# Token-overflow branch moved from the expert loop to the end of the kernel, the last expert group's second output half accumulated in PSUM on top of x2, and router and w_out preparation moved between engines

A Trainium2 kernel in Tile, reviewed for correctness before it was run.

## The reference

~~~python
import jax, jax.numpy as jnp
from jax import lax
import numpy as np
D_MODEL = 1024
BATCH = 1
SEQ = 512
DEPTH = 1
HEAD_DIM = 64
MOBA_HEADS = 8
MOBA_BLOCK = 256
MOBA_TOPK = 3
DSA_HEADS = 8
DSA_MAX_TOPK = 256
IDX_HEADS = 8
IDX_DIM = 64
N_GROUPS = 4
EXPERTS_PER_GROUP = 8
N_EXPERTS = N_GROUPS * EXPERTS_PER_GROUP
EXPERT_TOPK = 2
EXPERT_FF = 512
DISPATCH_BLOCK = 256
Q_CHUNK = 128
ROPE_THETA = 10000.0
RMS_EPS = 1e-6
NEG = -1e30
MOBA_WIDTH = MOBA_HEADS * HEAD_DIM
DSA_WIDTH = DSA_HEADS * HEAD_DIM
IDX_SCALE = (IDX_HEADS * IDX_DIM) ** -0.5
IN_SIZES = (MOBA_WIDTH,) * 3 + (DSA_WIDTH,) * 3 + (IDX_HEADS * IDX_DIM, IDX_DIM, IDX_HEADS, D_MODEL, D_MODEL)
IN_COLS = sum(IN_SIZES)
SPLIT_POINTS = tuple(int(v) for v in np.cumsum(IN_SIZES)[:-1])
kernel_name = "hybrid_moba_dsa_hier_moe_block"
def rms_norm(x, g):
    xf = x.astype(jnp.float32)
    y = xf * lax.rsqrt(jnp.mean(xf * xf, axis=-1, keepdims=True) + RMS_EPS)
    return (y * g.astype(jnp.float32)).astype(x.dtype)
def rope(x):
    s, d = x.shape[1], x.shape[-1]
    inv = jnp.power(ROPE_THETA, -jnp.arange(0, d, 2, dtype=jnp.float32) / d)
    ang = jnp.arange(s, dtype=jnp.float32)[:, None] * inv[None, :]
    ang = ang.reshape((s,) + (1,) * (x.ndim - 3) + (d // 2,))
    cos, sin = jnp.cos(ang), jnp.sin(ang)
    x1, x2 = jnp.split(x.astype(jnp.float32), 2, axis=-1)
    return jnp.concatenate([x1 * cos - x2 * sin, x1 * sin + x2 * cos], axis=-1).astype(x.dtype)
def masked_softmax(scores, mask):
    return jax.nn.softmax(jnp.where(mask, scores.astype(jnp.float32), NEG), axis=-1)
def moba_attend(q, k, v):
    h, s, d = q.shape
    nb = -(-s // MOBA_BLOCK)
    pad = nb * MOBA_BLOCK - s
    kb = jnp.pad(k, ((0, 0), (0, pad), (0, 0))).reshape(h, nb, MOBA_BLOCK, d)
    vb = jnp.pad(v, ((0, 0), (0, pad), (0, 0))).reshape(h, nb, MOBA_BLOCK, d)
    n_sel = max(1, min(MOBA_TOPK, nb - 1))
    own = jnp.arange(s) // MOBA_BLOCK
    k_mean = jnp.mean(kb.astype(jnp.float32), axis=2)
    gate = jnp.einsum('hsd,hnd->hsn', q.astype(jnp.float32), k_mean)
    past = jnp.arange(nb)[None, :] < own[:, None]
    gate = jnp.where(past[None], gate, NEG)
    _, sel = lax.top_k(gate, n_sel)
    sel_ok = sel < own[None, :, None]
    n_chunks = s // Q_CHUNK
    qc = q.reshape(h, n_chunks, Q_CHUNK, d).transpose(1, 0, 2, 3)
    selc = sel.reshape(h, n_chunks, Q_CHUNK, n_sel).transpose(1, 0, 2, 3)
    okc = sel_ok.reshape(h, n_chunks, Q_CHUNK, n_sel).transpose(1, 0, 2, 3)
    scale = d ** -0.5
    head_ix = jnp.arange(h)[:, None, None]
    def one_chunk(args):
        qi, si, oki, c = args
        q_pos = c * Q_CHUNK + jnp.arange(Q_CHUNK)
        blk = (c * Q_CHUNK) // MOBA_BLOCK
        k_sel = kb[head_ix, si]
        v_sel = vb[head_ix, si]
        k_own = lax.dynamic_index_in_dim(kb, blk, axis=1, keepdims=False)
        v_own = lax.dynamic_index_in_dim(vb, blk, axis=1, keepdims=False)
        s_sel = jnp.einsum('hqd,hqnkd->hqnk', qi, k_sel).reshape(h, Q_CHUNK, n_sel * MOBA_BLOCK) * scale
        s_own = jnp.einsum('hqd,hkd->hqk', qi, k_own) * scale
        m_sel = jnp.broadcast_to(oki[..., None], oki.shape + (MOBA_BLOCK,)).reshape(h, Q_CHUNK, n_sel * MOBA_BLOCK)
        k_pos = blk * MOBA_BLOCK + jnp.arange(MOBA_BLOCK)
        m_own = jnp.broadcast_to((k_pos[None, :] <= q_pos[:, None])[None], (h, Q_CHUNK, MOBA_BLOCK))
        p = masked_softmax(jnp.concatenate([s_sel, s_own], axis=-1),
                           jnp.concatenate([m_sel, m_own], axis=-1)).astype(v.dtype)
        p_sel = p[..., :n_sel * MOBA_BLOCK].reshape(h, Q_CHUNK, n_sel, MOBA_BLOCK)
        p_own = p[..., n_sel * MOBA_BLOCK:]
        return (jnp.einsum('hqnk,hqnkd->hqd', p_sel, v_sel)
                + jnp.einsum('hqk,hkd->hqd', p_own, v_own))
    out = lax.map(one_chunk, (qc, selc, okc, jnp.arange(n_chunks)))
    return out.transpose(1, 0, 2, 3).reshape(h, s, d)
def dsa_attend(q, k, v, q_idx, k_idx, w_idx):
    h, s, d = q.shape
    top = min(DSA_MAX_TOPK, s // 4)
    n_chunks = s // Q_CHUNK
    qc = q.reshape(h, n_chunks, Q_CHUNK, d).transpose(1, 0, 2, 3)
    qic = q_idx.reshape(n_chunks, Q_CHUNK, IDX_HEADS, IDX_DIM)
    wic = w_idx.reshape(n_chunks, Q_CHUNK, IDX_HEADS)
    k_pos = jnp.arange(s)
    kf = k_idx.astype(jnp.float32)
    scale = d ** -0.5
    def one_chunk(args):
        qi, qii, wi, c = args
        q_pos = c * Q_CHUNK + jnp.arange(Q_CHUNK)
        logits = jnp.einsum('qhd,sd->qhs', qii.astype(jnp.float32), kf)
        score = jnp.einsum('qh,qhs->qs', wi.astype(jnp.float32), jax.nn.relu(logits))
        score = jnp.where(k_pos[None, :] <= q_pos[:, None], score, NEG)
        _, idx = lax.top_k(score, top)
        ok = idx <= q_pos[:, None]
        k_sel = k[:, idx]
        v_sel = v[:, idx]
        sc = jnp.einsum('hqd,hqkd->hqk', qi, k_sel) * scale
        p = masked_softmax(sc, ok[None]).astype(v.dtype)
        return jnp.einsum('hqk,hqkd->hqd', p, v_sel)
    out = lax.map(one_chunk, (qc, qic, wic, jnp.arange(n_chunks)))
    return out.transpose(1, 0, 2, 3).reshape(h, s, d)
def hier_moe(h, w_group, b_group, w_expert, b_expert, w1, w3, w2):
    b, s, d = h.shape
    t = b * s
    xt = h.reshape(t, d)
    g_logit = (xt @ w_group + b_group).astype(jnp.float32)
    g_prob = jax.nn.softmax(g_logit, axis=-1)
    g_sel = jnp.argmax(g_logit, axis=-1)
    g_w = jnp.take_along_axis(g_prob, g_sel[:, None], axis=1)
    e_logit = (xt @ w_expert + b_expert).astype(jnp.float32).reshape(t, N_GROUPS, EXPERTS_PER_GROUP)
    e_logit = jnp.take_along_axis(e_logit, g_sel[:, None, None], axis=1)[:, 0]
    top_p, top_i = lax.top_k(jax.nn.softmax(e_logit, axis=-1), EXPERT_TOPK)
    gate = g_w * top_p / jnp.sum(top_p, axis=-1, keepdims=True)
    expert = g_sel[:, None] * EXPERTS_PER_GROUP + top_i
    n_asg = t * EXPERT_TOPK
    e_flat = expert.reshape(-1)
    order = jnp.argsort(e_flat)
    e_sorted = e_flat[order]
    tok_sorted = order // EXPERT_TOPK
    gate_sorted = gate.reshape(-1)[order].astype(h.dtype)
    counts = jnp.bincount(e_flat, length=N_EXPERTS)
    padded = (counts + DISPATCH_BLOCK - 1) // DISPATCH_BLOCK * DISPATCH_BLOCK
    ends = jnp.cumsum(padded)
    starts_pad = ends - padded
    starts = jnp.cumsum(counts) - counts
    dest = starts_pad[e_sorted] + jnp.arange(n_asg) - starts[e_sorted]
    n_blocks = -(-n_asg // DISPATCH_BLOCK) + N_EXPERTS
    xs = jnp.zeros((n_blocks * DISPATCH_BLOCK, d), h.dtype).at[dest].set(xt[tok_sorted])
    block_expert = jnp.minimum(
        jnp.searchsorted(ends, jnp.arange(n_blocks) * DISPATCH_BLOCK, side='right'), N_EXPERTS - 1)
    def expert_block(args):
        xb, e = args
        hid = jax.nn.silu(xb @ w1[e]) * (xb @ w3[e])
        return hid @ w2[e]
    ys = lax.map(expert_block, (xs.reshape(n_blocks, DISPATCH_BLOCK, d), block_expert)).reshape(-1, d)
    out = jax.ops.segment_sum(ys[dest] * gate_sorted[:, None], tok_sorted, num_segments=t)
    return out.reshape(b, s, d)
def hybrid_layer(x, g_mix, w_in, w_proj_a, w_proj_b, w_out, g_ffn,
                 w_group, b_group, w_expert, b_expert, w1, w3, w2):
    b, s, _ = x.shape
    h = rms_norm(x, g_mix)
    qa, ka, va, qb, kb, vb, qi, ki, wi, ga, gb = jnp.split(h @ w_in, SPLIT_POINTS, axis=-1)
    def heads(t, n):
        return t.reshape(b, s, n, HEAD_DIM)
    qa = rope(heads(qa, MOBA_HEADS)).transpose(0, 2, 1, 3)
    ka = rope(heads(ka, MOBA_HEADS)).transpose(0, 2, 1, 3)
    va = heads(va, MOBA_HEADS).transpose(0, 2, 1, 3)
    qb = rope(heads(qb, DSA_HEADS)).transpose(0, 2, 1, 3)
    kb = rope(heads(kb, DSA_HEADS)).transpose(0, 2, 1, 3)
    vb = heads(vb, DSA_HEADS).transpose(0, 2, 1, 3)
    qi = rope(qi.reshape(b, s, IDX_HEADS, IDX_DIM))
    ki = rope(ki)
    wi = wi * IDX_SCALE
    o_a = lax.map(lambda a: moba_attend(*a), (qa, ka, va))
    o_b = lax.map(lambda a: dsa_attend(*a), (qb, kb, vb, qi, ki, wi))
    o_a = o_a.transpose(0, 2, 1, 3).reshape(b, s, MOBA_WIDTH)
    o_b = o_b.transpose(0, 2, 1, 3).reshape(b, s, DSA_WIDTH)
    mixed = jax.nn.sigmoid(ga) * (o_a @ w_proj_a) + jax.nn.sigmoid(gb) * (o_b @ w_proj_b)
    x = x + mixed @ w_out
    x = x + hier_moe(rms_norm(x, g_ffn), w_group, b_group, w_expert, b_expert, w1, w3, w2)
    return x
def setup_inputs(seed: int = 0) -> dict:
    key = jax.random.key(seed)
    ks = jax.random.split(key, 16)
    nrm = jax.random.normal
    f32 = jnp.float32
    return {
        "x": nrm(ks[0], (BATCH, SEQ, D_MODEL), f32),
        "g_mix": 1.0 + 0.02 * nrm(ks[1], (DEPTH, D_MODEL), f32),
        "w_in": nrm(ks[2], (DEPTH, D_MODEL, IN_COLS), f32) * D_MODEL ** -0.5,
        "w_proj_a": nrm(ks[3], (DEPTH, MOBA_WIDTH, D_MODEL), f32) * MOBA_WIDTH ** -0.5,
        "w_proj_b": nrm(ks[4], (DEPTH, DSA_WIDTH, D_MODEL), f32) * DSA_WIDTH ** -0.5,
        "w_out": nrm(ks[5], (DEPTH, D_MODEL, D_MODEL), f32) * D_MODEL ** -0.5,
        "g_ffn": 1.0 + 0.02 * nrm(ks[6], (DEPTH, D_MODEL), f32),
        "w_group": nrm(ks[7], (DEPTH, D_MODEL, N_GROUPS), f32) * D_MODEL ** -0.5,
        "b_group": 0.01 * nrm(ks[8], (DEPTH, N_GROUPS), f32),
        "w_expert": nrm(ks[9], (DEPTH, D_MODEL, N_EXPERTS), f32) * D_MODEL ** -0.5,
        "b_expert": 0.01 * nrm(ks[10], (DEPTH, N_EXPERTS), f32),
        "w1": nrm(ks[11], (DEPTH, N_EXPERTS, D_MODEL, EXPERT_FF), f32) * D_MODEL ** -0.5,
        "w3": nrm(ks[12], (DEPTH, N_EXPERTS, D_MODEL, EXPERT_FF), f32) * D_MODEL ** -0.5,
        "w2": nrm(ks[13], (DEPTH, N_EXPERTS, EXPERT_FF, D_MODEL), f32) * EXPERT_FF ** -0.5,
        "g_final": 1.0 + 0.02 * nrm(ks[14], (D_MODEL,), f32),
    }
def reference(x, g_mix, w_in, w_proj_a, w_proj_b, w_out, g_ffn,
              w_group, b_group, w_expert, b_expert, w1, w3, w2, g_final):
    for l in range(DEPTH):
        x = hybrid_layer(x, g_mix[l], w_in[l], w_proj_a[l], w_proj_b[l], w_out[l], g_ffn[l],
                         w_group[l], b_group[l], w_expert[l], b_expert[l], w1[l], w3[l], w2[l])
    return rms_norm(x, g_final)
_drawn_inputs = setup_inputs
def setup_inputs(seed=0):
    import zlib
    import numpy as np
    out = dict(_drawn_inputs(seed))
    spreads = {}
    factors = {'g_mix': 2.706, 'b_group': 15.181, 'b_expert': 14.289, 'g_final': 8.255, 'g_ffn': 4.466}
    for name, (base, spread) in spreads.items():
        noise = np.random.default_rng([zlib.crc32(name.encode()), seed]).standard_normal(out[name].shape)
        drawn = base * np.exp(spread * noise) if base else spread * noise
        out[name] = __import__('jax').numpy.asarray(drawn.astype(out[name].dtype))
    for name, factor in factors.items():
        out[name] = (out[name] * factor).astype(out[name].dtype)
    return out
~~~

## The kernel before

This version passed the check below.

Parts that the change does not touch are left out, as marked.

~~~python
import math
from contextlib import ExitStack
import numpy as np
import concourse.bass as bass
import concourse.tile as tile
from concourse import mybir
from concourse._compat import with_exitstack
F32 = mybir.dt.float32
F32R = mybir.dt.float32r
BF16 = mybir.dt.bfloat16
F16 = mybir.dt.float16
I32 = mybir.dt.int32
U32 = mybir.dt.uint32
AF = mybir.ActivationFunctionType
ALU = mybir.AluOpType
AX = mybir.AxisListType
PSUM = bass.MemoryType.PSUM
P = 128
T = 512
D = 1024
NT = T // P
NK = D // P
DH = 64
NH = 8
TOPK = 128
NE = 32
NG = 4
EPG = 8
NL = 40
FF = 512
CAP = 32
QE = 4
NQ = NE // QE
PIECES = 24
REST = 6
CW = 256
EPS = 1e-6
NEG = -1e30
DROP = -3e38
BIGPOS = 1048576.0
IDX_SCALE = (8 * 64) ** -0.5
H2 = 1024.0
C_COLS = {}
def _const_block():
    parts = []
    def put(name, a):
        first = sum(p.shape[1] for p in parts)
        C_COLS[name] = (first, a.shape[1])
        parts.append(a.astype(np.float32))
    p = np.arange(P)[:, None]
    c = np.arange(P)[None, :]
    put("ident", (p == c) * 1.0)
    put("ones", np.ones((P, P)))
    put("slot", np.broadcast_to(np.arange(CAP)[None, :] - BIGPOS, (P, CAP)))
    put("iota", np.broadcast_to(np.arange(NE)[None, :], (P, NE)))
    put("tri", (p < c) * 1.0)
    return np.concatenate(parts, 1)
def _rope_block():
    inv = np.power(np.float32(10000.0), -np.arange(0, DH, 2, dtype=np.float32) / np.float32(DH))
    ang = np.arange(T, dtype=np.float32)[None, :] * inv.astype(np.float32)[:, None]
    cs = np.tile(np.repeat(np.cos(ang), 2, 0), (2, 1))
    sn = np.tile(np.stack([np.sin(ang), -np.sin(ang)], 1).reshape(DH, T), (2, 1))
    mask = np.zeros((P, T), np.float32)
    mask[:, T - P:] = np.where(np.arange(P)[None, :] <= np.arange(P)[:, None], 0.0, NEG)
    return np.stack([cs, sn, mask], 1).astype(np.float32)
CONST = _const_block()
ROPE = _rope_block()
CHUNKS = ["qi0", "qi1", "va0", "va1", "qa0", "ka0", "qa1", "ka1", "vb0", "vb1", "qb0", "kb0", "qb1", "kb1",
          "ga0", "ga1", "ga2", "ga3", "gb0", "gb1", "gb2", "gb3"]
BASE = {"qa": 0, "ka": 512, "va": 1024, "qb": 1536, "kb": 2048, "vb": 2560, "qi": 3072, "ki": 3584, "wi": 3648,
        "ga": 3656, "gb": 4680}
PAIRS = np.arange(DH).reshape(2, DH // 2).T.reshape(-1)
def _chunk_cols(name):
    base, n = BASE[name[:2]], int(name[2:])
    if name[0] in "qk":
        return (base + DH * (4 * n + np.arange(4))[:, None] + PAIRS[None, :]).reshape(-1)
    return base + CW * n + np.arange(CW)
PRIO = 500
SHARE = {"a0": (9.1, 4.4), "a1": (10.2, 3.4), "b0": (15.8, 6.3), "b1": (5, 3.7)}
RATIO = 0.55
N_RAW = 3
N_SLOTS, N_LEFT, N_RIGHT = 14, 3, 5
class Slots:
    def __init__(self):
        self.idle, self.held, self.count = [], {}, 0
    def add(self, pool, n, prefix):
        self.idle += [(pool, f"{prefix}{i}") for i in range(n)]
    def get(self, shape, dtype, name):
        assert self.idle, name
        assert math.prod(shape[1:]) * mybir.dt.size(dtype) <= 8192, (name, shape)
        place = self.idle.pop(0)
        self.count += 1
        t = place[0].tile(shape, dtype, tag=place[1], name=f"{name}_{self.count}")
        self.held[id(t)] = (place, t)
        return t
    def free(self, *tiles):
        for t in tiles:
            self.idle.append(self.held.pop(id(t))[0])
@with_exitstack
def layer_kernel(ctx: ExitStack, tc: tile.TileContext, xT, x, w_ki, w_ch, w_ab, w_out, g_mix, g_ffnk, g_fin, w_r, b_r,
                 w_e, const, rope, out):
    nc = tc.nc
    pe, act, dve, pool, sp = nc.tensor, nc.scalar, nc.vector, nc.gpsimd, nc.sync
    cp = ctx.enter_context(tc.tile_pool(name="cp", bufs=1))
    sm = ctx.enter_context(tc.tile_pool(name="sm", bufs=2))
    big = ctx.enter_context(tc.tile_pool(name="big", bufs=1))
    pm = ctx.enter_context(tc.tile_pool(name="pm", bufs=3, space=PSUM))
    pa = ctx.enter_context(tc.tile_pool(name="pa", bufs=2, space=PSUM))
    pt_ = ctx.enter_context(tc.tile_pool(name="pt_", bufs=2, space=PSUM))
    pb = ctx.enter_context(tc.tile_pool(name="pb", bufs=1, space=PSUM))
    S = Slots()
    S.add(big, N_SLOTS, "s")
    first_half = ExitStack()
    wp, t2r = [first_half.enter_context(tc.tile_pool(name=n, bufs=1, side="right")) for n in ("wp", "t2r")]
    upto_heads = ExitStack()
    c1, t2p = [upto_heads.enter_context(tc.tile_pool(name=n, bufs=1)) for n in ("c1", "t2p")]
    temps = {"r": (t2r, 8), "e": (t2p, 4), "p": (t2p, 3)}
    def t2(shape, dtype=F32, name="t2", tag="r"):
        return temps[tag][0].tile(shape, dtype, tag=tag, name=name, bufs=temps[tag][1])
    def small(shape, name, dtype=F32):
        return sm.tile(shape, dtype, tag=name, name=name)
    def bank(name="mm"):
        return pm.tile([P, 512], F32, tag="mm", name=name)
    def split(hi, lo, raw, eng):
        act.copy(hi, raw)
        eng.tensor_tensor(lo, raw, hi.bitcast(F32), ALU.subtract)
    def halves_of(hi, lo, src, place=None, engs=(dve, pool)):
        n = hi.shape[2]
        for a in range(0, NK, 4):
            raw = wp.tile([P, 4, n], F32, tag="raw", name="raw", bufs=N_RAW) if place is None else place[:, a:a + 4]
            sp.dma_start(out=raw, in_=src[:, a:a + 4])
            split(hi[:, a:a + 4], lo[:, a:a + 4], raw, engs[a // 4])
            yield
    def w_pair(n=CW):
        return [wp.tile([P, NK, n], F32R, tag=name, name=name, bufs=2) for name in ("wh", "wl")]
    def load_split(src, pair=None, place=None, engs=(dve, pool)):
        hi, lo = pair or w_pair()
        for _ in halves_of(hi, lo, src, place, engs):
            pass
        return hi, lo
    def w_out_raw(n, raw):
        for a in range(0, NK, 4):
            sp.dma_start(out=raw[:, a:a + 4], in_=w_out[n, :, a:a + 4])
        return raw
    def w_out_split(raw):
        hi, lo = [S.get([P, NK, CW], F32R, h) for h in ("woh", "wol")]
        for a in range(0, NK, 4):
            split(hi[:, a:a + 4], lo[:, a:a + 4], raw[:, a:a + 4], pool if a else dve)
        return hi, lo
    xg = cp.tile([P, NK], F32, name="xg")
    sp.dma_start(out=xg, in_=g_mix)
    raws = [S.get([P, NK, n], F32, "raw") for n in (P, CW)]
    wki = w_pair(P)
    load_ki = halves_of(*wki, w_ki, raws[0])
    xraw = [S.get([P, 4, T], F32, "xraw") for _ in range(2)]
    xh = [S.get([P, 4, T], F32R, "xh") for _ in range(2)]
    xl = [S.get([P, 4, T], F32R, "xl") for _ in range(2)]
    w_q0 = w_pair()
    load_q0 = halves_of(*w_q0, w_ch[CHUNKS.index("qa0")], raws[1])
    for k in range(NK):
        if k % 4 == 0:
            next(load_ki)
        r, h, l = xraw[k // 4][:, k % 4], xh[k // 4][:, k % 4], xl[k // 4][:, k % 4]
        sp.dma_start(out=r, in_=xT[:, k])
        act.activation(h, r, AF.Copy, scale=xg[:, k:k + 1])
        dve.scalar_tensor_tensor(l, r, xg[:, k:k + 1], h.bitcast(F32), ALU.mult, ALU.subtract)
        if k % 4 == 3:
            next(load_q0)
    S.free(*xraw, *raws)
    w_k0 = load_split(w_ch[CHUNKS.index("ka0")])
    cb = cp.tile([P, C_COLS["tri"][0]], F32, name="cb")
    sp.dma_start(out=cb, in_=const[:, :cb.shape[1]])
    def cst(name):
        a, n = C_COLS[name]
        return cb[:, a:a + n]
    ident, ones = cst("ident"), cst("ones")
    rc = c1.tile([P, 3, T], F32, name="rc")
    cosr, sinr, cmask = rc[:, 0], rc[:, 1], rc[:, 2]
    rbc = t2r.tile([P, T], F32, tag="rbc", name="rbc", bufs=1)
    xtok = [S.get([P, 2, D], F32, "xtok") for _ in range(2)]
    ssq = cp.tile([P, NT], F32, name="ssq")
    rstd = cp.tile([P, NT], F32, name="rstd")
    half = cp.tile([P, NT], F32, name="half")
    dve.memset(half, -0.5)
    junk = S.get([P, 2, D], F32, "junk")
    for t in range(NT):
        xt = xtok[t // 2][:, t % 2]
        sp.dma_start(out=xt, in_=x[t * P:(t + 1) * P])
        act.activation(junk[:, t % 2], xt, AF.Square, accum_out=ssq[:, t:t + 1])
    sp.dma_start(out=rc, in_=rope)
    dve.tensor_scalar(rstd, ssq, 1.0 / D, EPS, ALU.mult, ALU.add)
    pool.tensor_tensor(rstd, rstd, half, ALU.pow)
    in_order = ExitStack()
    in_order.enter_context(tc.manual_schedule(engines={mybir.EngineType.PE}))
    def xk(k, part):
        return (xh if part == 0 else xl)[k // 4][:, k % 4]
    def proj_T(w, col, ps, ks=range(NK), t0=0):
        hi, lo = w
        for k in ks:
            a, xhi, xlo, o = hi[:, k, col:col + P], xk(k, 0)[:, t0:], xk(k, 1)[:, t0:], ps[:, t0:]
            pe.matmul(o, a, xhi, start=k == 0, stop=False)
            pe.matmul(o, a, xlo, start=False, stop=False)
            pe.matmul(o, lo[:, k, col:col + P], xhi, start=False, stop=k == NK - 1)
            yield 0.64 * (T - t0) / T
    done, due = set(), [0.0]
    def run(gen, cost=1e9):
        due[0] += cost
        while due[0] > 0:
            c = next(gen, None)
            if c is None:
                due[0] = 0.0
            elif isinstance(c, str):
                done.add(c)
            else:
                due[0] -= c
    def run_to(gen, mark):
        while mark not in done:
            run(gen, 0.3)
        due[0] = 0.0
    def rope_of(ps, rows=P, t0=0):
        u, r, ps = t2([rows, T], name="ru")[:, t0:], t2([rows, T], name="r"), ps[:, t0:]
        rv = r[:, t0:]
        dve.tensor_tensor(rv, ps, sinr[:rows, t0:], ALU.mult)
        dve.stream_shuffle(u, rv, [i ^ 1 for i in range(32)])
        dve.tensor_tensor(ps, ps, cosr[:rows, t0:], ALU.mult)
# ... lines 226 to 238 left out
    LOW, UPP = slice(0, 64), slice(64, 128)
# ... lines 240 to 274 left out
    Q, K, V = {}, {}, {}
    psk = pb.tile([P, 512], F32, tag="o", name="psk")
# ... lines 277 to 281 left out
    ps_k = [pa.tile([P, 512], F32, tag="sc", name="ps_k") for _ in range(2)]
    run(proj_T(w_k0, 0, ps_k[0]))
    rps = pt_.tile([P, 512], F32, tag="tr", name="rps")
# ... lines 285 to 303 left out
    wi = c1.tile([P, NT, NH], F32, name="wi")
    bias_b = {i: c1.tile([P, (i + 1) * P], F32, name=f"bias{i}") for i in range(1, NT)}
# ... lines 306 to 336 left out
    def attend(quad, work):
# ... lines 338 to 343 left out
        def scores(pr, i):
# ... lines 345 to 347 left out
            for s in range(2):
                j = 2 * pr + s
                ps = pa.tile([P, 512], F32, tag="sc", name="ps")
# ... lines 351 to 360 left out
        def transposes(pr, i):
            n = (i + 1) * P
            pts[pr, i] = []
            for e in es.pop((pr, i)):
                tr = pt_.tile([P, 512], F32, tag="tr", name="tr")
# ... lines 366 to 370 left out
        def values(pr, i):
            if i == 0:
                ops[pr] = pb.tile([P, 512], F32, tag="o", name="ops")
# ... lines 374 to 402 left out
    def branch_w(br, n, tag="wl"):
        with tc.high_priority(PRIO):
            both = wp.tile([P, 2, 4, CW], F32R, tag=tag, name="wab", bufs=2)
            raw = wp.tile([P, 4, CW], F32, tag="raw", name="raw", bufs=N_RAW)
# ... lines 407 to 409 left out
    def branch_out(wo, br, b):
        oh, ol = oT[br]
        py = bank()
        for k in range(4):
            a = wo[:, 0, k, b * P:(b + 1) * P]
            pe.matmul(py, a, oh[:, k], start=k == 0, stop=False)
            pe.matmul(py, a, ol[:, k], start=False, stop=False)
            pe.matmul(py, wo[:, 1, k, b * P:(b + 1) * P], oh[:, k], start=False, stop=k == 3)
            yield 0.64
        return py
    ma = []
    def merge_a():
        for n in range(4):
            wg, wo, gs = chunk(f"ga{n}"), branch_w(0, n), []
            for b in range(2):
                gs.append((yield from gate(wg, b)))
            for b in range(2):
                c, g = 2 * n + b, gs[b]
                py = yield from branch_out(wo, "a", b)
                if not ma:
                    ma.extend(S.get([P, 4, T], F32, "ma") for _ in range(2))
                dve.scalar_tensor_tensor(ma[c // 4][:, c % 4], g, 1.0, py, ALU.add, ALU.mult)
    gb = []
    wbs = []
    def gates_b():
        for n in range(4):
            wg = chunk(f"gb{n}")
            for b in range(2):
                gb.append((yield from gate(wg, b)))
        wbs.extend(branch_w(1, n, "wl" if n < 2 else "wh") for n in range(4))
    def together(g1, g2, share):
        owed = 0.0
        for c in g1:
            yield c
            owed += share
            while owed >= 1:
                owed -= 1
                c = next(g2, None)
                if c is not None:
                    yield c
        yield from g2
    def pair_of_outputs():
        return S.get([P, 4, T], F32R, "oh"), S.get([P, 4, T], F32R, "ol")
    def others():
# ... lines 454 to 459 left out
        yield from merge_a()
        S.free(*oT["a"])
        yield from qk("qb1", "kb1")
        yield "b1"
# ... lines 464 to 470 left out
    attend("a1", work)
    S.free(V["a"])
    run_to(work, "b0")
    oT["b"] = pair_of_outputs()
    for i in range(1, NT):
        topk(i)
    attend("b0", work)
    x2 = []
    def x2t(t):
        return x2[t // 2][:, t % 2]
    for t in range(NT):
        if t % 2 == 0:
            x2.append(S.get([P, 2, D], F32, "x2"))
        sp.dma_start(out=x2t(t), in_=x[t * P:(t + 1) * P])
    run_to(work, "b1")
    attend("b1", work)
    run_to(work, "end")
    S.free(V["b"], *xh, *xl)
    upto_heads.close()
    S.add(ctx.enter_context(tc.tile_pool(name="more0", bufs=1, reuse_waits="tile")), N_LEFT, "m0")
    todo = [(q, i) for q in range(NQ) for i in range(PIECES)]
    gfn, have, kept = [], {}, [0]
    def fetch(n):
        for _ in range(n):
            if not todo or len(S.idle) <= kept[0]:
                return
            if todo[0] == (NQ - 1, PIECES - 4) and not gfn:
                gfn.append(S.get([P, D], F32, "gfn"))
                sp.dma_start(out=gfn[0], in_=g_fin)
                if not S.idle:
                    return
            q, i = todo.pop(0)
            have[q, i] = S.get([P, QE * FF], F32, "we")
            sp.dma_start(out=have[q, i], in_=w_e[q, i])
    def spend(q, i):
        S.free(have.pop((q, i)))
        fetch(1)
    mt = [S.get([P, 2, NK, P], F32R, "mt") for _ in range(NT)]
    ws = []
    raws = [w_out_raw(n, S.get([P, NK, CW], F32, "wraw")) for n in range(2)]
    br = cp.tile([P, NL], F32, name="br")
    gfk = cp.tile([P, NK], F32, name="gfk")
    gf8 = cp.tile([P, NK], F32, name="gf8")
    early = S.get([P, NK * NL + P], F32, "early")
    wr, tri = early[:, :NK * NL].rearrange("p (k c) -> p k c", k=NK), early[:, NK * NL:]
    for dst, src in ((br, b_r), (gfk, g_ffnk), (wr, w_r), (tri, const[:, C_COLS["tri"][0]:])):
        sp.dma_start(out=dst, in_=src)
    dve.tensor_scalar(gf8, gfk, 1.0 / H2, None, ALU.mult)
    for k in range(NK):
        dve.tensor_scalar(wr[:, k], wr[:, k], gf8[:, k:k + 1], None, ALU.mult)
    for n in range(4):
        wo = wbs[n]
        if n in (1, 2):
            raws.append(w_out_raw(n + 1, wp.tile([P, NK, CW], F32, tag="wl", name="wraw", bufs=2)))
        for b in range(2):
            c = 2 * n + b
            g, py = gb[c], None
            gen = branch_out(wo, "b", b)
            while py is None:
                try:
                    next(gen)
                except StopIteration as e:
                    py = e.value
            dve.scalar_tensor_tensor(py, g, 1.0, py, ALU.add, ALU.mult)
            dve.tensor_tensor(py, ma[c // 4][:, c % 4], py, ALU.add)
            if c in (0, 2):
                ws.append(w_out_split(raws[c // 2]))
                S.free(raws[c // 2])
            if c == 5:
                ws.append(w_out_split(raws[2]))
                fetch(len(S.idle))
            for t in range(NT):
                mv, h, l = py[:, t * P:(t + 1) * P], mt[t][:, 0, c], mt[t][:, 1, c]
                act.activation(h, mv, AF.Copy, scale=0.5)
                dve.scalar_tensor_tensor(l, mv, 0.5, h.bitcast(F32), ALU.mult, ALU.subtract)
    S.free(*oT["b"], *ma)
    ws.append(w_out_split(raws[3]))
    in_order.close()
    first_half.close()
    tb = ctx.enter_context(tc.tile_pool(name="tb", bufs=1, side="right", reuse_waits="tile"))
    temps.update({n: (tb, b) for n, b in (("sel", 1), ("selT", 1), ("hT", 2), ("xs", 1), ("y", 3))})
    S.add(ctx.enter_context(tc.tile_pool(name="more1", bufs=1, side="right", reuse_waits="tile")), N_RIGHT, "m1")
    ordered = ExitStack()
    ordered.enter_context(tc.manual_schedule(engines={mybir.EngineType.SP}))
    misc = t2([P, 4 * P], name="misc", tag="y")
    def x2_chunk(n, t, between={}):
        hi, lo = ws[n]
        ps = bank()[:, :CW]
        for k in range(NK):
            for f, *args in between.get(k, ()):
                f(*args)
            a = mt[t][:, 0, k]
            pe.matmul(ps, a, hi[:, k], start=k == 0, stop=False)
            pe.matmul(ps, a, lo[:, k], start=False, stop=False)
            pe.matmul(ps, mt[t][:, 1, k], hi[:, k], start=False, stop=k == NK - 1)
        o = x2t(t)[:, n * CW:(n + 1) * CW]
        dve.tensor_tensor(o, ps, o, ALU.add)
    E = {}
    G = cp.tile([P, NT, NE], F32, name="G")
    pos = cp.tile([P, NT, NE], F32, name="pos")
    ecum = cp.tile([P, 2, NE], F32, name="ecum")
    rs2 = cp.tile([P, NT], F32, name="rs2")
    iota = cst("iota")
    h2 = []
    lps = pb.tile([P, 512], F32, tag="o", name="lps")
    ssp, pre = cp.tile([P, NT, 4], F32, name="ssp"), cp.tile([P, NT], F32, name="pre")
    zero = t2([P, NT * NL], name="zero", tag="hT")
    dve.memset(zero, 0.0)
    pe.matmul(lps[:, :NT * NL], ident, zero, start=True, stop=False, skip_group_check=True)
    seq = [(n, t) for n in range(2) for t in range(NT)] + [(n, t) for t in range(NT) for n in (2, 3)]
    xts = {}
    def turn(n, t):
        xc = x2t(t)[:, n * CW:(n + 1) * CW]
        tr = pa.tile([P, 512], F32, tag="sc", name="xtr")
        for k in range(2):
            pe.transpose(tr[:, k * P:(k + 1) * P], xc[:, k * P:(k + 1) * P], ident)
        a = 2 * P * (seq.index((n, t)) % 2)
        xs = xts[n, t] = misc[:, a:a + 2 * P].rearrange("p (k q) -> p k q", k=2)
        act.copy(xs, tr[:, :CW].rearrange("p (k q) -> p k q", k=2))
        junk = t2([P, CW], name="junk", tag="hT")
        act.activation(junk, xc, AF.Square, accum_out=ssp[:, t, n:n + 1])
        if n == 2:
            dve.tensor_reduce(pre[:, t:t + 1], ssp[:, t, 0:3], AX.X, ALU.add)
            dve.tensor_scalar(pre[:, t:t + 1], pre[:, t:t + 1], 1.0 / (D * H2 * H2), EPS / (H2 * H2), ALU.mult, ALU.add)
        if n == 3:
            r = rs2[:, t:t + 1]
            dve.scalar_tensor_tensor(r, ssp[:, t, 3:4], 1.0 / (D * H2 * H2), pre[:, t:t + 1], ALU.mult, ALU.add)
            pool.tensor_tensor(r, r, half[:, 0:1], ALU.pow)
    def logits(n, t):
        xs = xts.pop((n, t))
        for k in range(2):
            pe.matmul(lps[:, t * NL:(t + 1) * NL], xs[:, k], wr[:, 2 * n + k], start=False, stop=n + k == 4,
                      skip_group_check=True)
    routes = {}
    def route(t):
        lg = small([P, NL], "lg")
        dve.scalar_tensor_tensor(lg, lps[:, t * NL:(t + 1) * NL], rs2[:, t:t + 1], br, ALU.mult, ALU.add)
        gv, gi = small([P, 8], "gv"), small([P, 8], "gi", U32)
        dve.max(gv, lg[:, :8])
        dve.max_index(gi, gv, lg[:, :8])
        pen = small([P, NG], "pen")
        dve.tensor_scalar(pen, iota[:, :NG], gi[:, 0:1], NEG, ALU.not_equal, ALU.mult)
        el = lg[:, 8:]
        eg = el.rearrange("p (g e) -> p g e", g=NG)
        dve.tensor_tensor(eg, eg, pen.unsqueeze(2).to_broadcast([P, NG, EPG]), ALU.add)
        ev_, ei = small([P, 8], "ev"), small([P, 8], "ei", U32)
        dve.max(ev_, el)
        dve.max_index(ei, ev_, el)
        o1 = small([P, NE], "o1")
        dve.tensor_scalar(o1, iota, ei[:, 0:1], None, ALU.is_equal)
        E[t] = sm.tile([P, NE], F32, tag=f"E{t % 2}", name="E", bufs=1)
        dve.scalar_tensor_tensor(E[t], iota, ei[:, 1:2], o1, ALU.is_equal, ALU.add)
        routes[t] = lg, gv, ev_, ei, o1
    def place(t):
        pps = pt_.tile([P, 512], F32, tag="tr", name="pps")
# ... lines 626 to 680 left out
    for n, t in seq:
# ... lines 682 to 692 left out
        if n == 3:
            S.free(mt[t])
            if t % 2 == 0:
                fetch(1)
        if (n, t) not in seq[-2:]:
            turn(n, t)
            logits(n, t)
# ... lines 700 to 704 left out
        if n == 2 and t == NT - 1:
            S.free(*ws[2])
            fetch(2)
    S.free(*ws[3])
    xs = t2([P, NK, 2, P], name="xs", tag="xs")
    def up(m, k, hs, ps, xs, w):
        for h in hs:
            for e in range(QE):
                pe.matmul(ps[h][CAP * e:CAP * (e + 1)], xs[:, k, h, CAP * e:CAP * (e + 1)], w[:, e * FF:(e + 1) * FF],
                          start=k == 0, stop=k == NK - 1)
    def down(k, ys, hT, w):
        for h in range(2):
            for e in range(QE):
                pe.matmul(ys[h][CAP * e:CAP * (e + 1)], hT[h][:, k, CAP * e:CAP * (e + 1)], w[:, e * FF:(e + 1) * FF],
                          start=k == 0, stop=k == 3)
    def two(pool_, tag, name):
        return [pool_.tile([P, 512], F32, tag=tag, name=name) for _ in range(2)]
    def transposed(gsel):
        tr = bank("gtr")
        for t in range(NT):
            pe.transpose(tr[:, t * P:(t + 1) * P], gsel[:, t], ident)
        selT = t2([P, T], F32R, name="selT", tag="selT")
        gate = small([P, 2], "gate")
        dve.tensor_scalar(selT, tr, 0.0, None, ALU.not_equal)
        dve.tensor_reduce(gate, tr.rearrange("p (h t) -> p h t", h=2), AX.X, ALU.max)
        return selT, gate
    def gated(sel, G):
        gsel = t2([P, NT, QE, CAP], name="gsel", tag="hT")
        for a in range(2):
            dve.tensor_tensor(gsel[:, 2 * a:2 * a + 2], sel[:, 2 * a:2 * a + 2],
                              G[:, 2 * a:2 * a + 2].unsqueeze(3).to_broadcast([P, 2, QE, CAP]), ALU.mult)
        return transposed(gsel.rearrange("p t e s -> p t (e s)"))
    def silu_of(h1):
        both = t2([P, 2, FF], name="silu", tag="y")
        out = [both[:, h] for h in range(2)]
        for h in range(2):
            act.activation(out[h], h1[h], AF.Silu)
        return out
    def hidden(a, h3, gate):
        for h in range(2):
            dve.scalar_tensor_tensor(a[h], a[h], gate[:, h:h + 1], h3[h], ALU.mult, ALU.mult)
    def hidden_T(a, h):
        tr = bank("htr")
        for k in range(4):
            pe.transpose(tr[:, k * P:(k + 1) * P], a[h][:, k * P:(k + 1) * P], ident)
        hT = t2([P, 4, P], name="hT", tag="hT")
        act.copy(hT, tr.rearrange("p (k s) -> p k s", k=4))
        return hT
    def parts_of(ys):
        out = []
        for h in range(2):
            y = t2([P, 2, 512], F32R, name="y", tag="y")
            split(y[:, 0], y[:, 1], ys[h], dve)
            out.append(y)
        return out
    def combine(selT, y, c, t):
        ps = bank("cps")
        sl = selT[:, t * P:(t + 1) * P]
        pe.matmul(ps, sl, y[t // 2][:, 0], start=True, stop=False)
        pe.matmul(ps, sl, y[t // 2][:, 1], start=False, stop=True)
        o = x2t(t)[:, c * 512:(c + 1) * 512]
        dve.tensor_tensor(o, ps, o, ALU.add)
    def rest_of_tokens():
        own = t2([P, 1024], name="own", tag="y")
        n = NT * NE
        pe_, ge_, tmp = [own[:, a * n:(a + 1) * n].rearrange("p (t e) -> p t e", t=NT) for a in range(3)]
        sel = own[:, 3 * n:3 * n + NT * P // 2].bitcast(F16).rearrange("p (t e s) -> p t e s", t=NT, e=QE)
        xs = S.get([P, NK, 2, P], F32, "xsr")
        dve.tensor_copy(pe_, pos)
        dve.tensor_copy(ge_, G)
        with tc.For_i(0, NQ, 1) as qv:
            def weights(i):
                w = S.get([P, QE * FF], F32, "wf")
                sp.dma_start(out=w, in_=w_e[bass.ds(qv, 1), i].rearrange("q p c -> p (q c)"))
                return w
            for r in range(1, 2 * P // CAP):
                dve.tensor_scalar(pe_[:, :, :QE], pe_[:, :, :QE], float(CAP), None, ALU.subtract)
                one_hot(sel, 0, 0, NT, pe_)
                for h in range(2):
                    for a in (0, 4):
                        gather(xs, sel, h, a)
                selT, gate = gated(sel, ge_[:, :, :QE])
                hs = []
                for m in range(2):
                    hs.append(two(pa, "sc", "h1") if m == 0 else two(pt_, "tr", "h3"))
                    for k in range(NK):
                        w = weights(NK * m + k)
                        up(m, k, range(2), hs[m], xs, w)
                        S.free(w)
                a = silu_of(hs[0])
                hidden(a, hs[1], gate)
                hT = [hidden_T(a, h) for h in range(2)]
                for c in range(2):
                    ys = two(pa, "sc", "y0") if c == 0 else two(pt_, "tr", "y1")
                    for k in range(4):
                        w = weights(2 * NK + 4 * c + k)
                        down(k, ys, hT, w)
                        S.free(w)
                    y = parts_of(ys)
                    for t in range(NT):
                        combine(selT, y, c, t)
            for v in (pe_, ge_):
                dve.tensor_copy(tmp[:, :, :NE - QE], v[:, :, QE:])
                dve.tensor_copy(v[:, :, :NE - QE], tmp[:, :, :NE - QE])
        S.free(xs)
    def use(q, i, f, *args):
        f(*args, have[q, i])
        spend(q, i)
    for a in (0, 4):
# ... lines 814 to 816 left out
    route(NT - 1)
    h1 = two(pa, "sc", "h1")
    for k in range(NK):
        up(0, k, (0,), h1, xs, have[0, k])
        if k == 5:
            h2_parts(NT - 1)
            place(NT - 1)
            S.free(early)
    for a in (0, 4):
        gather(xs, sel, 1, a)
    in_order.close()
    gates(NT - 1)
    fetch(len(S.idle))
    cps = pt_.tile([P, 512], F32, tag="tr", name="cps")
    pe.matmul(cps[:, :2 * NE], ones, ecum.rearrange("p h e -> p (h e)"), start=True, stop=True)
    cmax = cp.tile([P, 1], F32, name="cmax")
    dve.tensor_reduce(cmax, cps[:, :2 * NE], AX.X, ALU.max)
    cint = cp.tile([P, 1], I32, name="cint")
    dve.tensor_copy(cint, cmax)
    last = NQ - 1
    in_order.enter_context(tc.manual_schedule(engines={mybir.EngineType.PE}))
    waiting = []
    for q in range(NQ):
        if q == REST:
            for f in waiting:
                f()
            waiting = []
            in_order.close()
            ordered.close()
            rv = nc.values_load(cint[0:1, 0:1], min_val=0, max_val=T)
            with tc.If(rv > CAP):
                rest_of_tokens()
            ordered.enter_context(tc.manual_schedule(engines={mybir.EngineType.SP}))
            in_order.enter_context(tc.manual_schedule(engines={mybir.EngineType.PE}))
            kept[0] = 0
            fetch(len(S.idle))
        if q > 0:
            h1 = two(pa, "sc", "h1")
        for k in range(NK):
            use(q, k, up, 0, k, (1,) if q == 0 else range(2), h1, xs)
            if k and waiting:
                waiting.pop(0)()
        for f in waiting:
            f()
        a = silu_of(h1)
        selT, gate = gated(sel, G[:, :, QE * q:QE * (q + 1)])
        h3 = two(pt_, "tr", "h3")
        for k in range(NK):
            use(q, NK + k, up, 1, k, range(2), h3, xs)
        hidden(a, h3, gate)
        if q < last:
            sel = t2([P, NT, QE, CAP], F16, name="sel", tag="sel")
            for t in range(0, NT, 2):
                one_hot(sel[:, t:t + 2], QE * (q + 1), t, 2)
            xs = t2([P, NK, 2, P], name="xs", tag="xs")
            for b in (0, 4):
                gather(xs, sel, 0, b)
        hT = [hidden_T(a, h) for h in range(2)]
        if q < last:
            for b in (0, 4):
                gather(xs, sel, 1, b)
        if q == REST - 1:
            kept[0] = NK
        ys = two(pa, "sc", "y0")
        for k in range(4):
            use(q, 2 * NK + k, down, k, ys, hT)
        y = parts_of(ys)
        if q == last:
            break
        ys = two(pt_, "tr", "y1")
        for k in range(4):
            use(q, 2 * NK + 4 + k, down, k, ys, hT)
            if k:
                combine(selT, y, 0, k - 1)
        combine(selT, y, 0, NT - 1)
        y = parts_of(ys)
        waiting = [lambda t=t, y=y, selT=selT: combine(selT, y, 1, t) for t in range(NT)]
    in_order.close()
    ordered.close()
    fo = [S.get([P, D], F32, "fo") for _ in range(NT)]
    def squares(t, c):
        junk = t2([P, 512], name="junk", tag="hT")
        act.activation(junk, x2t(t)[:, c * 512:(c + 1) * 512], AF.Square, scale=D ** -0.5, accum_out=ssp[:, t, c:c + 1])
    def first_half(t):
        combine(selT, y, 0, t)
        squares(t, 0)
        dve.tensor_scalar(ssp[:, t, 0:1], ssp[:, t, 0:1], EPS, None, ALU.add)
        pool.tensor_tensor(fo[t][:, :512], x2t(t)[:, :512], gfn[0][:, :512], ALU.mult)
    ys = two(pt_, "tr", "y1")
    for k in range(4):
        use(q, 2 * NK + 4 + k, down, k, ys, hT)
        first_half(k)
    y = parts_of(ys)
    for t in range(NT):
        combine(selT, y, 1, t)
        squares(t, 1)
        r = small([P, 1], "fin")
        pool.tensor_tensor(r, ssp[:, t, 1:2], ssp[:, t, 0:1], ALU.add)
        pool.tensor_tensor(r, r, half[:, 0:1], ALU.pow)
        act.activation(fo[t][:, :512], fo[t][:, :512], AF.Copy, scale=r)
        sp.dma_start(out=out[t * P:(t + 1) * P, :512], in_=fo[t][:, :512])
        dve.scalar_tensor_tensor(fo[t][:, 512:], x2t(t)[:, 512:], r, gfn[0][:, 512:], ALU.mult, ALU.mult)
        sp.dma_start(out=out[t * P:(t + 1) * P, 512:], in_=fo[t][:, 512:])
def host_layout(inputs):
    f = {k: np.asarray(v) for k, v in inputs.items()}
    w_in = f["w_in"][0]
    def pk(a, nk):
        return np.ascontiguousarray(a.reshape(nk, P, -1).transpose(1, 0, 2))
    ki = np.zeros((D, P), np.float32)
    ki[:, :DH] = w_in[:, BASE["ki"] + PAIRS]
    ki[:, DH:DH + NH] = w_in[:, BASE["wi"]:BASE["wi"] + NH]
    w_e = np.empty((NQ, PIECES, P, QE, FF), np.float32)
    for m, n in enumerate(("w1", "w3")):
        w_e[:, NK * m:NK * (m + 1)] = f[n][0].reshape(NQ, QE, NK, P, FF).transpose(0, 2, 3, 1, 4)
    w_e[:, 2 * NK:] = f["w2"][0].reshape(NQ, QE, 4, P, 2, 512).transpose(0, 4, 2, 3, 1, 5).reshape(NQ, NK, P, QE, FF)
    ab = np.stack([np.stack([pk(f[n][0][:, c * CW:(c + 1) * CW], 4) for c in range(4)]) for n in ("w_proj_a", "w_proj_b")])
    return {
        "xT": pk(f["x"][0].T, NK), "x": f["x"][0], "w_ki": pk(ki, NK),
# ... lines 935 to 940 left out
        "b_r": np.broadcast_to(np.concatenate([f["b_group"][0], np.full(4, NEG, np.float32), f["b_expert"][0]]),
                               (P, NL)).copy(),
        "w_e": w_e.reshape(NQ, PIECES, P, QE * FF), "const": CONST, "rope": ROPE,
    }
ORDER = ["xT", "x", "w_ki", "w_ch", "w_ab", "w_out", "g_mix", "g_ffnk", "g_fin", "w_r", "b_r", "w_e", "const",
         "rope"]
def kernel(**inputs):
    import concourse.bacc as _bacc
    import concourse.tile as _tile
    from concourse import mybir as _mybir
    from concourse.bass_utils import run_bass_kernel_spmd as _run
    nc = _bacc.Bacc("TRN2", target_bir_lowering=False, num_devices=1)
    laid = host_layout(inputs)
    arrays, args = {}, []
    for name in ORDER:
        a = laid[name]
        arrays[f"in_{name}_dram"] = a
        args.append(nc.dram_tensor(f"in_{name}_dram", a.shape, _mybir.dt.from_np(a.dtype), kind="ExternalInput").ap())
    args.append(nc.dram_tensor("out_0_dram", (T, D), F32, kind="ExternalOutput").ap())
    with _tile.TileContext(nc, schedule_with_timeline_sim=True) as tc:
        layer_kernel(tc, *args)
    r = _run(nc, [arrays], core_ids=[0])
    return r.results[0]["out_0_dram"].reshape(1, T, D)
~~~

## The change

The rare branch for experts with more than CAP tokens used to sit in the middle of the expert loop, where it forced a flush, broke the manual PE and SP order and kept slots idle. It now runs after the normal output has been written, and when taken it adds the missing tokens and writes the output again. For the last group, an identity matmul puts the second half of x2 into four PSUM banks, the gated expert outputs accumulate on top, and the final norm reads PSUM directly. Router weight scaling and most w_out splits go to GpSimd, behind the mt writes, to relieve VectorE.

~~~diff
--- before.py
+++ after.py
@@ -31,9 +31,8 @@
 CAP = 32
 QE = 4
 NQ = NE // QE
 PIECES = 24
-REST = 6
 CW = 256
 EPS = 1e-6
 NEG = -1e30
 DROP = -3e38
@@ -141,12 +140,12 @@
     def w_out_raw(n, raw):
         for a in range(0, NK, 4):
             sp.dma_start(out=raw[:, a:a + 4], in_=w_out[n, :, a:a + 4])
         return raw
-    def w_out_split(raw):
+    def w_out_split(raw, eng):
         hi, lo = [S.get([P, NK, CW], F32R, h) for h in ("woh", "wol")]
         for a in range(0, NK, 4):
-            split(hi[:, a:a + 4], lo[:, a:a + 4], raw[:, a:a + 4], pool if a else dve)
+            split(hi[:, a:a + 4], lo[:, a:a + 4], raw[:, a:a + 4], eng)
         return hi, lo
     xg = cp.tile([P, NK], F32, name="xg")
     sp.dma_start(out=xg, in_=g_mix)
     raws = [S.get([P, NK, n], F32, "raw") for n in (P, CW)]
@@ -488,12 +487,12 @@
     S.free(V["b"], *xh, *xl)
     upto_heads.close()
     S.add(ctx.enter_context(tc.tile_pool(name="more0", bufs=1, reuse_waits="tile")), N_LEFT, "m0")
     todo = [(q, i) for q in range(NQ) for i in range(PIECES)]
-    gfn, have, kept = [], {}, [0]
+    gfn, have = [], {}
     def fetch(n):
         for _ in range(n):
-            if not todo or len(S.idle) <= kept[0]:
+            if not todo or not S.idle:
                 return
             if todo[0] == (NQ - 1, PIECES - 4) and not gfn:
                 gfn.append(S.get([P, D], F32, "gfn"))
                 sp.dma_start(out=gfn[0], in_=g_fin)
@@ -515,10 +514,8 @@
     wr, tri = early[:, :NK * NL].rearrange("p (k c) -> p k c", k=NK), early[:, NK * NL:]
     for dst, src in ((br, b_r), (gfk, g_ffnk), (wr, w_r), (tri, const[:, C_COLS["tri"][0]:])):
         sp.dma_start(out=dst, in_=src)
     dve.tensor_scalar(gf8, gfk, 1.0 / H2, None, ALU.mult)
-    for k in range(NK):
-        dve.tensor_scalar(wr[:, k], wr[:, k], gf8[:, k:k + 1], None, ALU.mult)
     for n in range(4):
         wo = wbs[n]
         if n in (1, 2):
             raws.append(w_out_raw(n + 1, wp.tile([P, NK, CW], F32, tag="wl", name="wraw", bufs=2)))
@@ -532,20 +529,22 @@
                 except StopIteration as e:
                     py = e.value
             dve.scalar_tensor_tensor(py, g, 1.0, py, ALU.add, ALU.mult)
             dve.tensor_tensor(py, ma[c // 4][:, c % 4], py, ALU.add)
-            if c in (0, 2):
-                ws.append(w_out_split(raws[c // 2]))
-                S.free(raws[c // 2])
-            if c == 5:
-                ws.append(w_out_split(raws[2]))
-                fetch(len(S.idle))
             for t in range(NT):
                 mv, h, l = py[:, t * P:(t + 1) * P], mt[t][:, 0, c], mt[t][:, 1, c]
                 act.activation(h, mv, AF.Copy, scale=0.5)
                 dve.scalar_tensor_tensor(l, mv, 0.5, h.bitcast(F32), ALU.mult, ALU.subtract)
+            if c == 0:
+                pool.tensor_tensor(wr, wr, gf8.unsqueeze(2).to_broadcast([P, NK, NL]), ALU.mult)
+            if c in (1, 3):
+                ws.append(w_out_split(raws[c // 2], pool))
+                S.free(raws[c // 2])
+            if c == 5:
+                ws.append(w_out_split(raws[2], pool))
+                fetch(len(S.idle))
     S.free(*oT["b"], *ma)
-    ws.append(w_out_split(raws[3]))
+    ws.append(w_out_split(raws[3], dve))
     in_order.close()
     first_half.close()
     tb = ctx.enter_context(tc.tile_pool(name="tb", bufs=1, side="right", reuse_waits="tile"))
     temps.update({n: (tb, b) for n, b in (("sel", 1), ("selT", 1), ("hT", 2), ("xs", 1), ("y", 3))})
@@ -763,8 +762,11 @@
         pe.matmul(ps, sl, y[t // 2][:, 0], start=True, stop=False)
         pe.matmul(ps, sl, y[t // 2][:, 1], start=False, stop=True)
         o = x2t(t)[:, c * 512:(c + 1) * 512]
         dve.tensor_tensor(o, ps, o, ALU.add)
+    def with_x(ps, t):
+        pe.matmul(ps, ident, x2t(t)[:, 512:], start=True, stop=False, skip_group_check=True)
+        return ps
     def rest_of_tokens():
         own = t2([P, 1024], name="own", tag="y")
         n = NT * NE
         pe_, ge_, tmp = [own[:, a * n:(a + 1) * n].rearrange("p (t e) -> p t e", t=NT) for a in range(3)]
@@ -836,21 +838,8 @@
     last = NQ - 1
     in_order.enter_context(tc.manual_schedule(engines={mybir.EngineType.PE}))
     waiting = []
     for q in range(NQ):
-        if q == REST:
-            for f in waiting:
-                f()
-            waiting = []
-            in_order.close()
-            ordered.close()
-            rv = nc.values_load(cint[0:1, 0:1], min_val=0, max_val=T)
-            with tc.If(rv > CAP):
-                rest_of_tokens()
-            ordered.enter_context(tc.manual_schedule(engines={mybir.EngineType.SP}))
-            in_order.enter_context(tc.manual_schedule(engines={mybir.EngineType.PE}))
-            kept[0] = 0
-            fetch(len(S.idle))
         if q > 0:
             h1 = two(pa, "sc", "h1")
         for k in range(NK):
             use(q, k, up, 0, k, (1,) if q == 0 else range(2), h1, xs)
@@ -863,8 +852,10 @@
         h3 = two(pt_, "tr", "h3")
         for k in range(NK):
             use(q, NK + k, up, 1, k, range(2), h3, xs)
         hidden(a, h3, gate)
+        if q == last:
+            total = {t: with_x(p.tile([P, 512], F32, tag=tag, name="fin"), t) for t, p, tag in ((3, pb, "o"), (2, pm, "mm"))}
         if q < last:
             sel = t2([P, NT, QE, CAP], F16, name="sel", tag="sel")
             for t in range(0, NT, 2):
                 one_hot(sel[:, t:t + 2], QE * (q + 1), t, 2)
@@ -874,10 +865,8 @@
         hT = [hidden_T(a, h) for h in range(2)]
         if q < last:
             for b in (0, 4):
                 gather(xs, sel, 1, b)
-        if q == REST - 1:
-            kept[0] = NK
         ys = two(pa, "sc", "y0")
         for k in range(4):
             use(q, 2 * NK + k, down, k, ys, hT)
         y = parts_of(ys)
@@ -892,32 +881,50 @@
         y = parts_of(ys)
         waiting = [lambda t=t, y=y, selT=selT: combine(selT, y, 1, t) for t in range(NT)]
     in_order.close()
     ordered.close()
+    for t in range(2):
+        total[t] = with_x(pa.tile([P, 512], F32, tag="sc", name="fin"), t)
     fo = [S.get([P, D], F32, "fo") for _ in range(NT)]
-    def squares(t, c):
-        junk = t2([P, 512], name="junk", tag="hT")
-        act.activation(junk, x2t(t)[:, c * 512:(c + 1) * 512], AF.Square, scale=D ** -0.5, accum_out=ssp[:, t, c:c + 1])
+    def square(t, c, v):
+        junk, o = t2([P, 512], name="junk", tag="hT"), ssp[:, t, c:c + 1]
+        act.activation(junk, v, AF.Square, scale=D ** -0.5, accum_out=o)
+        if c == 0:
+            dve.tensor_scalar(o, o, EPS, None, ALU.add)
     def first_half(t):
-        combine(selT, y, 0, t)
-        squares(t, 0)
-        dve.tensor_scalar(ssp[:, t, 0:1], ssp[:, t, 0:1], EPS, None, ALU.add)
+        square(t, 0, x2t(t)[:, :512])
         pool.tensor_tensor(fo[t][:, :512], x2t(t)[:, :512], gfn[0][:, :512], ALU.mult)
+    def second_half(t, v):
+        square(t, 1, v)
+        r = small([P, 1], "fin")
+        pool.tensor_tensor(r, ssp[:, t, 1:2], ssp[:, t, 0:1], ALU.add)
+        pool.tensor_tensor(r, r, half[:, 0:1], ALU.pow)
+        if t < 2:
+            dve.tensor_scalar(fo[t][:, :512], fo[t][:, :512], r, None, ALU.mult)
+        else:
+            act.activation(fo[t][:, :512], fo[t][:, :512], AF.Copy, scale=r)
+        sp.dma_start(out=out[t * P:(t + 1) * P, :512], in_=fo[t][:, :512])
+        dve.scalar_tensor_tensor(fo[t][:, 512:], v, r, gfn[0][:, 512:], ALU.mult, ALU.mult)
+        sp.dma_start(out=out[t * P:(t + 1) * P, 512:], in_=fo[t][:, 512:])
     ys = two(pt_, "tr", "y1")
     for k in range(4):
         use(q, 2 * NK + 4 + k, down, k, ys, hT)
+        combine(selT, y, 0, k)
         first_half(k)
     y = parts_of(ys)
     for t in range(NT):
-        combine(selT, y, 1, t)
-        squares(t, 1)
-        r = small([P, 1], "fin")
-        pool.tensor_tensor(r, ssp[:, t, 1:2], ssp[:, t, 0:1], ALU.add)
-        pool.tensor_tensor(r, r, half[:, 0:1], ALU.pow)
-        act.activation(fo[t][:, :512], fo[t][:, :512], AF.Copy, scale=r)
-        sp.dma_start(out=out[t * P:(t + 1) * P, :512], in_=fo[t][:, :512])
-        dve.scalar_tensor_tensor(fo[t][:, 512:], x2t(t)[:, 512:], r, gfn[0][:, 512:], ALU.mult, ALU.mult)
-        sp.dma_start(out=out[t * P:(t + 1) * P, 512:], in_=fo[t][:, 512:])
+        sl = selT[:, t * P:(t + 1) * P]
+        for part in range(2):
+            pe.matmul(total[t], sl, y[t // 2][:, part], start=False, stop=part == 1, skip_group_check=True)
+        second_half(t, total[t])
+    rv = nc.values_load(cint[0:1, 0:1], min_val=0, max_val=T)
+    with tc.If(rv > CAP):
+        for t in range(NT):
+            dve.tensor_copy(x2t(t)[:, 512:], total[t])
+        rest_of_tokens()
+        for t in range(NT):
+            first_half(t)
+            second_half(t, x2t(t)[:, 512:])
 def host_layout(inputs):
     f = {k: np.asarray(v) for k, v in inputs.items()}
     w_in = f["w_in"][0]
     def pk(a, nk):
~~~

## The check

The check is the build for the chip, then a run in the instruction-level simulator with its race detector on. The run must end, and the outputs must be finite and agree with the reference within bounds. The ways it can end:

A. it passes
B. a data race: two accesses to the same memory (SBUF, PSUM or DRAM) that nothing orders, a PSUM bank conflict among them
C. a semaphore race: a wait that different increments can meet, or an increment or clear that is not ordered with a wait and can change what the wait sees
D. deadlock or hang: instructions wait on each other for ever, whether the build finds the cycle, the simulator stops, or the run times out
E. NaN or inf turns up in an output or on the way
F. wrong values: finite, but they differ from the reference by more than the check allows
G. a read of memory that was never written or still holds another tile's data, or an access out of bounds
H. the build refuses the kernel: no space, an operand or instruction that the hardware rules do not allow, or a check of the builder such as low-precision accumulation
I. the chip stops the program with an error

## The review, before the run

**PSUM banks.** The pools hold 3 + 2 + 2 + 1 = 8 banks. `total[3]` takes the only `pb` bank, whose earlier tile `lps` is last read by `route(NT - 1)`, before the loop. `total[2]` takes one of three `pm` banks. That leaves two for `htr` and `cps`, each released by one ACT or DVE read.

This works only if slots come from a free pool, not strict rotation. The old kernel already relied on that: `own` holds one of three `y` buffers while many `silu` and `y` tiles pass through the others.

`total[0]` and `total[1]` take both `sc` banks after `parts_of(ys)` has read `y0`. Nothing else on the common path wants `sc` after that. The last `y1` pair uses `pt_`, free after `hidden`.

**Accumulation.** Each `total[t]` has its own bank. `with_x` opens it with `start=True, stop=False`, and two matmuls follow with `start=False`, the second with `stop`. No other `start` touches those banks, so the written-bits survive. These are writes to one tile, so Tile orders them. Multiplying fp32 x2 by `ident` keeps its values, and float32r products add in fp32 PSUM.

**Is x2 complete when read?** The second-half combines of group 6 sit in `waiting`. They are popped at k = 1..4 of group 7, before `total` is built. Later `combine(selT, y, 0, k)` writes only columns 0..511. No contribution is lost or counted twice.

**Readers of `total`.** ACT squares it. DVE's `scalar_tensor_tensor` needs `r`, which depends on that square's `accum_out`, so the two PSUM reads are serial. Each DVE instruction has one PSUM input.

**Slots.** There are 14 + 3 + 5 = 22. At the end x2 holds 2, `h2` 2, `gfn` 1 and `fo` 4, all weight pieces have been spent, and room remains for `xsr` and `wf`. `kept` is therefore no longer needed. When `gfn` takes the one idle slot, `fetch` returns, but later `spend` calls still bring every remaining piece before its use.

**Manual order.** PE and SP now stay in order through all eight groups. Groups 6 and 7 repeat the earlier pattern, and no weight load waits on a later PE instruction.

**`hT` tag.** `junk` waits for `hT` buffers held until `down` with k = 3. That `down` does not depend on `junk`, and the old tail had the same shape.

**w_out and wr.** Splits at c = 1, 3, 5 take and free the same slot counts as at 0, 2, 5. `raws[c // 2]` is still 0 then 1. `wr` is scaled at c = 0, before any `logits`. Its broadcast of `gf8` matches `[P, NK, NL]`, and all operands are in SBUF, as the Trainium skill's PSUM page requires of GpSimd.

**Overflow branch.** `total` is copied back to x2 before `rest_of_tokens`, and both halves are renormalised from fresh `ssp` values. The second store to `out` follows the first: rewriting `fo[t]` waits for the DMA that reads it. About 16 assignments per expert per token half are expected against CAP = 32, so the branch is probably skipped in the run, but it must still build.

**Least trusted place.** Inside `tc.If`, `h1 = two(pa, "sc", "h1")` within the `For_i` needs both banks of `total[0]` and `total[1]`. Their last reader is the `tensor_copy` in the same If. If a tile allocated outside could be released only after the If, the build would find a slot deadlock. The shown parts of the old kernel have no tile whose last reader is in the If and whose slot is wanted again there. A release depends on its accessors, and here they all precede the loop, so a release inside the If should be legal.

The remaining suspicions close in the code; this one closes only by how releases work.

A 68%, B 3%, C 2%, D 14%, E 1%, F 4%, G 3%, H 4%, I 1%

Forecast: A

## The result

The version deadlocked.

~~~text
DeadlockException: Deadlock detected!
Tile gps_7892 (needed by I-7878, BassTileLoopBlock from kernel.py::777) is waiting for a slot of tag 'mm' of pool 'pm' (bufs=3); only 1 of that tag's slots is held (by fin_7673), but this control-flow block can't start until as many are free as its body uses.
If the tiles on a line above must be live at the same time, raise bufs= for their tag or give some of them another tag.
  line 967, in kernel: with _tile.TileContext(nc, schedule_with_timeline_sim=True) as tc:
~~~

## The repair

A later version passed the same check. Against the failing version:

~~~diff
--- before.py
+++ after.py
@@ -910,22 +910,22 @@
         use(q, 2 * NK + 4 + k, down, k, ys, hT)
         combine(selT, y, 0, k)
         first_half(k)
     y = parts_of(ys)
     for t in range(NT):
         sl = selT[:, t * P:(t + 1) * P]
         for part in range(2):
             pe.matmul(total[t], sl, y[t // 2][:, part], start=False, stop=part == 1, skip_group_check=True)
         second_half(t, total[t])
+    for t in range(NT):
+        act.copy(x2t(t)[:, 512:], total[t])
     rv = nc.values_load(cint[0:1, 0:1], min_val=0, max_val=T)
     with tc.If(rv > CAP):
-        for t in range(NT):
-            dve.tensor_copy(x2t(t)[:, 512:], total[t])
         rest_of_tokens()
         for t in range(NT):
             first_half(t)
             second_half(t, x2t(t)[:, 512:])
 def host_layout(inputs):
     f = {k: np.asarray(v) for k, v in inputs.items()}
     w_in = f["w_in"][0]
     def pk(a, nk):
         return np.ascontiguousarray(a.reshape(nk, P, -1).transpose(1, 0, 2))
~~~

## Why

**The holder.** At `if q == last:` the kernel builds `total` with `for t, p, tag in ((3, pb, "o"), (2, pm, "mm"))`. So `total[2]` is the only tile named `fin` in pool `pm`, and it must be the message's `fin_7673`. Two accumulating matmuls and `second_half(t, total[t])` then use it. Its last reader is `dve.tensor_copy(x2t(t)[:, 512:], total[t])`, the first statement inside `with tc.If(rv > CAP):`.

**The waiter.** It comes later in code order. After the copies the If calls `rest_of_tokens()`. Counting from the hunk header that starts at new line 762, line 777 is `with tc.For_i(0, NQ, 1) as qv:`, so I-7878 is that loop's block. `gps_7892` belongs to its body; it is presumably allocated in `gather`, whose lines are left out. The body also calls `bank` for `gtr`, `htr` and `cps`.

**The arithmetic.** Tag `mm` has three slots and `fin_7673` holds one, so two are free. The message says the block cannot start until as many are free as its body uses, so the body must ask for all three. The loop therefore waits for `total[2]`, a tile written before the If and last read inside it.

In plain code order the copy precedes the loop, so the slot looks free in time. The builder did not count it so.

**What the evidence does not settle.**
- At least two readings fit. A tile from outside may be given back only after the If. Or the loop's demand may be put to the whole If, which is scheduled as one unit; then the If waits for a slot that only its own copy can release.
- How the builder reaches three for `mm` is not shown. If it were simply `bufs`, then `own`, which holds one of three `y` slots across this same loop in the versions that passed, would have to be counted apart, perhaps because the body itself uses it.
- `total[0]` and `total[1]` hold both `sc` banks, and the loop's `h1` and `y0` want both. That looks like the same fault, but the message names only `mm` (not run).

**Why the change brought it in.** Before it, `for f in waiting: f()` ran every pending `combine` ahead of the If. In the shown code no PSUM tile allocated before the If then had a reader inside it.

**The repair.** It moves the four copies above `values_load` and the If. The last reader of every `total[t]` now precedes the If, so all four banks can be given back before the block starts. This is a cure: the banks really are free, and `x2` holds its final second half on either path. The price is four copies even when the branch is skipped.

The value stays right. Each copy follows the final matmuls into `total[t]`, and on the common path nothing reads `x2t(t)[:, 512:]` afterwards.

Going from `dve.tensor_copy` to `act.copy` is not shown to matter; the position is what fits the message. The other changes (the `w_out` splits, the `wr` scaling, the removal of `kept`) stayed in the version that passed, so they are not by themselves the cause.

Raising `bufs=`, as the message suggests, has no room: the pools already hold 3 + 2 + 2 + 1 = 8 banks, all that the Trainium skill's PSUM page lists.

## On a chip

Nothing reaches a chip: the exception is raised while the kernel is built, at the `TileContext` line, so no program exists to run. The fault concerns how the builder hands out slots, and nothing shown points to harm on silicon. This rests on the tool message.

## The review in hindsight

The review named the likely cause, though on another tag, but chose A. Under the least trusted place it wrote: "If a tile allocated outside could be released only after the If, the build would find a slot deadlock." It then closed the point with "A release depends on its accessors, and here they all precede the loop, so a release inside the If should be legal." That was an assumption about how releases meet a control-flow block; no line of the kernel supports it.

The review had the warning in hand. It observed that the shown parts of the old kernel have "no tile whose last reader is in the If and whose slot is wanted again there". That means the pattern had no passing precedent in the shown code, which should have raised D well above 14%. The old `for f in waiting: f()` ahead of the If showed how a version that passed avoided it.

The review also counted `mm` only on the common path: "That leaves two for `htr` and `cps`". It did not count the `gtr`, `htr` and `cps` banks that the `For_i` body asks for while `total[2]` holds one. Its suspicion fell on `sc` alone; the message names `mm`.

The code does not state the builder's release rule, so reading could make the deadlock likely but not certain.

## What to carry to other kernels

When a change leaves a tile alive into a conditional block, compare its tag with every tag used in that block and in loops nested there. A last reader that stands first inside the block did not free the slot in time here; moving that reader above the block did. Count the slots a loop body wants as one demand against what is free when the block starts, plus any that tiles used in the body already hold, not allocation by allocation in code order. With all eight PSUM banks handed out, there is no room to raise `bufs`.
